# Attention scores rebuilt as three 64-row products per component, with a hi/lo layout for the Q and K scratch, and merged DMAs in the attention phase

A Trainium2 kernel in Tile, reviewed for correctness before it was run.

## The reference

~~~python
import math
import jax, jax.numpy as jnp
from jax import lax
import numpy as np
D_MODEL = 1024
BATCH = 1
SEQ = 1024
DEPTH = 2
CTX_LEN = 256
GRID_W = 64
N_MIXERS = 3
EPS = 1e-6
D_FF = 4 * D_MODEL
ATTN_HEADS = 8
ATTN_HD = D_MODEL // ATTN_HEADS // 2
ATTN_VD = 2 * ATTN_HD
QK_COLS = ATTN_HEADS * 2 * ATTN_HD
V_COLS = ATTN_HEADS * ATTN_VD
Q_BLOCK = 128
ROPE_BASE = 10000.0
S5_GROUP = 16
S5_GROUPS = D_MODEL // S5_GROUP
S5_STATE = 64
S5_CHUNK = 128
LRU_BW = 256
LRU_WIDTH = ((4 * D_MODEL // 3 + LRU_BW - 1) // LRU_BW) * LRU_BW
LRU_BLOCKS = LRU_WIDTH // LRU_BW
LRU_C = 8.0
CONV_W = 4
CONV_LEFT = 2
kernel_name = "hybrid_diffattn_s5_rglru_ctxprefix"
def rmsnorm(x, g):
    xf = x.astype(jnp.float32)
    y = xf * lax.rsqrt(jnp.mean(xf * xf, axis=-1, keepdims=True) + EPS)
    return (y * g.astype(jnp.float32)).astype(x.dtype)
def _linear_combine(left, right):
    a_l, b_l = left
    a_r, b_r = right
    return a_l * a_r, a_r * b_l + b_r
def axial_rope(row, col):
    n_freq = ATTN_HD // 4
    inv = ROPE_BASE ** (-jnp.arange(n_freq, dtype=jnp.float32) / n_freq)
    ang = jnp.concatenate([row[:, None].astype(jnp.float32) * inv,
                           col[:, None].astype(jnp.float32) * inv], axis=-1)
    return jnp.cos(ang), jnp.sin(ang)
def apply_rope(t, cos, sin):
    half = ATTN_HD // 2
    tf = t.astype(jnp.float32)
    t1, t2 = tf[..., :half], tf[..., half:]
    cs = cos[:, None, None, :]
    sn = sin[:, None, None, :]
    out = jnp.concatenate([t1 * cs - t2 * sn, t1 * sn + t2 * cs], axis=-1)
    return out.astype(t.dtype)
def diff_attention(h_lat, h_ctx, w_qkv, w_o, lam_vecs, subln_g, lambda_init, rope, need_ctx):
    bsz, seq, _ = h_lat.shape
    cos, sin = rope
    scale = ATTN_HD ** -0.5
    def heads_qk(t):
        return t.reshape(t.shape[0], t.shape[1], ATTN_HEADS, 2, ATTN_HD)
    def heads_v(t):
        return t.reshape(t.shape[0], t.shape[1], ATTN_HEADS, ATTN_VD)
    q_l, k_l, v_l = jnp.split(jnp.einsum('btd,de->bte', h_lat, w_qkv), [QK_COLS, 2 * QK_COLS], axis=-1)
    q_l = apply_rope(heads_qk(q_l), cos, sin) * scale
    k_l = apply_rope(heads_qk(k_l), cos, sin)
    k_c, v_c = jnp.split(jnp.einsum('btd,de->bte', h_ctx, w_qkv[:, QK_COLS:]), [QK_COLS], axis=-1)
    k_c, v_c = heads_qk(k_c), heads_v(v_c)
    k_all = jnp.concatenate([k_c, k_l], axis=1)
    v_all = jnp.concatenate([v_c, heads_v(v_l)], axis=1)
    lf = lam_vecs.astype(jnp.float32)
    lam = jnp.exp(jnp.sum(lf[0] * lf[1])) - jnp.exp(jnp.sum(lf[2] * lf[3])) + lambda_init
    def attend(q, k, v):
        s = jnp.einsum('bqhcd,bkhcd->bhcqk', q, k).astype(jnp.float32)
        p = jax.nn.softmax(s, axis=-1)
        w = p[:, :, 0] - lam * p[:, :, 1]
        o = jnp.einsum('bhqk,bkhe->bqhe', w.astype(v.dtype), v)
        return rmsnorm(o, subln_g) * (1.0 - lambda_init)
    n_blocks = seq // Q_BLOCK
    qb = jnp.moveaxis(q_l.reshape(bsz, n_blocks, Q_BLOCK, ATTN_HEADS, 2, ATTN_HD), 1, 0)
    o_l = lax.map(lambda qq: attend(qq, k_all, v_all), qb)
    o_l = jnp.moveaxis(o_l, 0, 1).reshape(bsz, seq, V_COLS)
    y_lat = jnp.einsum('bte,ed->btd', o_l, w_o)
    y_ctx = None
    if need_ctx:
        q_c = heads_qk(jnp.einsum('btd,de->bte', h_ctx, w_qkv[:, :QK_COLS])) * scale
        o_c = attend(q_c, k_c, v_c).reshape(bsz, h_ctx.shape[1], V_COLS)
        y_ctx = jnp.einsum('bte,ed->btd', o_c, w_o)
    return y_lat, y_ctx
def s5_discretize(a_re, a_im, b_re, b_im, log_dt):
    lam = lax.complex(a_re.astype(jnp.float32), a_im.astype(jnp.float32))
    dt = jnp.exp(log_dt.astype(jnp.float32))[:, None]
    lam_bar = jnp.exp(lam * dt)
    b_mat = lax.complex(b_re.astype(jnp.float32), b_im.astype(jnp.float32))
    b_bar = ((lam_bar - 1.0) / lam)[..., None] * b_mat
    return lam_bar, b_bar
def s5_scan(u, lam_bar, b_bar, c_mat, h0):
    bsz, t_len, _ = u.shape
    n_chunks = t_len // S5_CHUNK
    ug = u.astype(jnp.float32).reshape(bsz, n_chunks, S5_CHUNK, S5_GROUPS, S5_GROUP)
    ug = jnp.moveaxis(ug, 1, 0)
    a = jnp.broadcast_to(lam_bar, (bsz, S5_CHUNK, S5_GROUPS, S5_STATE))
    def step(h, uc):
        bu = jnp.einsum('gpc,btgc->btgp', b_bar, uc.astype(jnp.complex64))
        a_cum, hs = lax.associative_scan(_linear_combine, (a, bu), axis=1)
        hs = hs + a_cum * h[:, None]
        y = jnp.real(jnp.einsum('gcp,btgp->btgc', c_mat, hs))
        return hs[:, -1], y
    h_last, ys = lax.scan(step, h0, ug)
    return jnp.moveaxis(ys, 0, 1).reshape(bsz, t_len, D_MODEL), h_last
def s5_mixer(h_lat, h_ctx, a_re, a_im, b_re, b_im, c_re, c_im, log_dt, d_skip, w_glu, need_ctx):
    bsz = h_lat.shape[0]
    lam_f, b_f = s5_discretize(a_re[0], a_im[0], b_re[0], b_im[0], log_dt[0])
    lam_b, b_b = s5_discretize(a_re[1], a_im[1], b_re[1], b_im[1], log_dt[1])
    c_f = lax.complex(c_re[0].astype(jnp.float32), c_im[0].astype(jnp.float32))
    c_b = lax.complex(c_re[1].astype(jnp.float32), c_im[1].astype(jnp.float32))
    zeros = jnp.zeros((bsz, S5_GROUPS, S5_STATE), jnp.complex64)
    y_cf, h_cf = s5_scan(h_ctx, lam_f, b_f, c_f, zeros)
    y_cb, h_cb = s5_scan(h_ctx[:, ::-1], lam_b, b_b, c_b, zeros)
    y_lf, _ = s5_scan(h_lat, lam_f, b_f, c_f, h_cf)
    y_lb, _ = s5_scan(h_lat[:, ::-1], lam_b, b_b, c_b, h_cb)
    d32 = d_skip.astype(jnp.float32)
    def glu(y, h):
        g = jax.nn.gelu(y.astype(h.dtype))
        o1, o2 = jnp.split(jnp.einsum('btd,de->bte', g, w_glu), 2, axis=-1)
        return o1 * jax.nn.sigmoid(o2)
    y_lat = glu(y_lf + y_lb[:, ::-1] + d32 * h_lat.astype(jnp.float32), h_lat)
    y_ctx = glu(y_cf + y_cb[:, ::-1] + d32 * h_ctx.astype(jnp.float32), h_ctx) if need_ctx else None
    return y_lat, y_ctx
def depthwise_conv(u, w, b):
    out = lax.conv_general_dilated(u, w[:, None, :], window_strides=(1,),
                                   padding=[(CONV_LEFT, CONV_W - 1 - CONV_LEFT)],
                                   dimension_numbers=('NWC', 'WIO', 'NWC'),
                                   feature_group_count=u.shape[-1])
    return out + b
def rglru_mixer(h_lat, h_ctx, w_in, conv_w, conv_b, w_gate, b_gate, a_param, w_out, need_ctx):
    bsz = h_lat.shape[0]
    def branches(h):
        gate_in, rec_in = jnp.split(jnp.einsum('btd,de->bte', h, w_in), 2, axis=-1)
        return jax.nn.gelu(gate_in), depthwise_conv(rec_in, conv_w, conv_b)
    def gate_terms(u, d):
        t_len = u.shape[1]
        ub = u.reshape(bsz, t_len, LRU_BLOCKS, LRU_BW)
        g = jnp.einsum('btnh,knhe->kbtne', ub, w_gate[d]).reshape(2, bsz, t_len, LRU_WIDTH)
        g = g.astype(jnp.float32) + b_gate[d][:, None, None, :].astype(jnp.float32)
        r = jax.nn.sigmoid(g[0])
        ig = jax.nn.sigmoid(g[1])
        log_a = -LRU_C * r * jax.nn.softplus(-a_param[d].astype(jnp.float32))
        a = jnp.exp(log_a)
        b = jnp.sqrt(-jnp.expm1(2.0 * log_a)) * (ig * u.astype(jnp.float32))
        return a, b
    def run(ab, h0):
        a_cum, hs = lax.associative_scan(_linear_combine, ab, axis=1)
        return hs + a_cum * h0[:, None, :]
    g_c, u_c = branches(h_ctx)
    g_l, u_l = branches(h_lat)
    zeros = jnp.zeros((bsz, LRU_WIDTH), jnp.float32)
    hc_f = run(gate_terms(u_c, 0), zeros)
    hc_b = run(gate_terms(u_c[:, ::-1], 1), zeros)
    hl_f = run(gate_terms(u_l, 0), hc_f[:, -1])
    hl_b = run(gate_terms(u_l[:, ::-1], 1), hc_b[:, -1])
    y_lat = jnp.einsum('bte,ed->btd', (hl_f + hl_b[:, ::-1]).astype(g_l.dtype) * g_l, w_out)
    y_ctx = None
    if need_ctx:
        y_ctx = jnp.einsum('bte,ed->btd', (hc_f + hc_b[:, ::-1]).astype(g_c.dtype) * g_c, w_out)
    return y_lat, y_ctx
def sqrelu_mlp(h, w1, w2):
    return jnp.einsum('btf,fd->btd', jnp.square(jax.nn.relu(jnp.einsum('btd,df->btf', h, w1))), w2)
def setup_inputs(seed: int = 0) -> dict:
    key = jax.random.key(seed)
    ks = iter(jax.random.split(key, 40))
    f32 = jnp.float32
    def nrm(shape, scale):
        return jax.random.normal(next(ks), shape, f32) * scale
    n_a = len(range(0, DEPTH, N_MIXERS))
    n_b = len(range(1, DEPTH, N_MIXERS))
    n_c = len(range(2, DEPTH, N_MIXERS))
    x = nrm((BATCH, SEQ, D_MODEL), 1.0)
    c = nrm((BATCH, D_MODEL), 1.0)
    ctx = nrm((BATCH, CTX_LEN, D_MODEL), 1.0)
    c_ctx = nrm((D_MODEL,), 1.0)
    ada_w = nrm((DEPTH, D_MODEL, 6 * D_MODEL), 0.5 * D_MODEL ** -0.5)
    ada_b = nrm((DEPTH, 6 * D_MODEL), 0.01)
    norm_g = 1.0 + nrm((DEPTH, 4, D_MODEL), 0.01)
    mlp_w1 = nrm((DEPTH, D_MODEL, D_FF), D_MODEL ** -0.5)
    mlp_w2 = nrm((DEPTH, D_FF, D_MODEL), D_FF ** -0.5)
    attn_w_qkv = nrm((n_a, D_MODEL, 2 * QK_COLS + V_COLS), D_MODEL ** -0.5)
    attn_w_o = nrm((n_a, V_COLS, D_MODEL), V_COLS ** -0.5)
    attn_lambda = nrm((n_a, 4, ATTN_HD), 0.1)
    attn_subln = 1.0 + nrm((n_a, ATTN_VD), 0.01)
    s5_a_re = -0.5 + nrm((n_b, 2, S5_GROUPS, S5_STATE), 0.01)
    s5_a_im = jnp.pi * jnp.arange(S5_STATE, dtype=f32) * jnp.ones((n_b, 2, S5_GROUPS, 1), f32)
    s5_b_re = nrm((n_b, 2, S5_GROUPS, S5_STATE, S5_GROUP), (2 * S5_GROUP) ** -0.5)
    s5_b_im = nrm((n_b, 2, S5_GROUPS, S5_STATE, S5_GROUP), (2 * S5_GROUP) ** -0.5)
    s5_c_re = nrm((n_b, 2, S5_GROUPS, S5_GROUP, S5_STATE), S5_STATE ** -0.5)
    s5_c_im = nrm((n_b, 2, S5_GROUPS, S5_GROUP, S5_STATE), S5_STATE ** -0.5)
    s5_log_dt = jax.random.uniform(next(ks), (n_b, 2, S5_GROUPS), f32, math.log(1e-3), math.log(1e-1))
    s5_d = nrm((n_b, D_MODEL), 1.0)
    s5_w_glu = nrm((n_b, D_MODEL, 2 * D_MODEL), D_MODEL ** -0.5)
    lru_w_in = nrm((n_c, D_MODEL, 2 * LRU_WIDTH), D_MODEL ** -0.5)
    lru_conv_w = nrm((n_c, CONV_W, LRU_WIDTH), CONV_W ** -0.5)
    lru_conv_b = nrm((n_c, LRU_WIDTH), 0.01)
    lru_w_gate = nrm((n_c, 2, 2, LRU_BLOCKS, LRU_BW, LRU_BW), LRU_BW ** -0.5)
    lru_b_gate = nrm((n_c, 2, 2, LRU_WIDTH), 0.01)
    a0 = jax.random.uniform(next(ks), (n_c, 2, LRU_WIDTH), f32, 0.9, 0.999)
    s = a0 ** (1.0 / LRU_C)
    lru_a_param = jnp.log(s) - jnp.log1p(-s)
    lru_w_out = nrm((n_c, LRU_WIDTH, D_MODEL), LRU_WIDTH ** -0.5)
    return {"x": x, "c": c, "ctx": ctx, "c_ctx": c_ctx,
            "ada_w": ada_w, "ada_b": ada_b, "norm_g": norm_g, "mlp_w1": mlp_w1, "mlp_w2": mlp_w2,
            "attn_w_qkv": attn_w_qkv, "attn_w_o": attn_w_o, "attn_lambda": attn_lambda, "attn_subln": attn_subln,
            "s5_a_re": s5_a_re, "s5_a_im": s5_a_im, "s5_b_re": s5_b_re, "s5_b_im": s5_b_im,
            "s5_c_re": s5_c_re, "s5_c_im": s5_c_im, "s5_log_dt": s5_log_dt, "s5_d": s5_d, "s5_w_glu": s5_w_glu,
            "lru_w_in": lru_w_in, "lru_conv_w": lru_conv_w, "lru_conv_b": lru_conv_b, "lru_w_gate": lru_w_gate,
            "lru_b_gate": lru_b_gate, "lru_a_param": lru_a_param, "lru_w_out": lru_w_out}
def reference(x, c, ctx, c_ctx, ada_w, ada_b, norm_g, mlp_w1, mlp_w2,
              attn_w_qkv, attn_w_o, attn_lambda, attn_subln,
              s5_a_re, s5_a_im, s5_b_re, s5_b_im, s5_c_re, s5_c_im, s5_log_dt, s5_d, s5_w_glu,
              lru_w_in, lru_conv_w, lru_conv_b, lru_w_gate, lru_b_gate, lru_a_param, lru_w_out):
    seq = x.shape[1]
    rows = seq // GRID_W
    row = jnp.repeat(jnp.arange(rows), GRID_W)
    col = jnp.tile(jnp.arange(GRID_W), rows)
    rope = axial_rope(row, col)
    xc = ctx
    sc = jax.nn.silu(c)
    scc = jax.nn.silu(c_ctx)
    for i in range(DEPTH):
        need_ctx = i < DEPTH - 1
        mod_l = (jnp.einsum('bd,de->be', sc, ada_w[i]) + ada_b[i])[:, None, :]
        mod_c = jnp.einsum('d,de->e', scc, ada_w[i]) + ada_b[i]
        sh1, s1, g1, sh2, s2, g2 = jnp.split(mod_l, 6, axis=-1)
        csh1, cs1, cg1, csh2, cs2, cg2 = jnp.split(mod_c, 6, axis=-1)
        h_lat = rmsnorm(x, norm_g[i, 0]) * (1.0 + s1) + sh1
        h_ctx = rmsnorm(xc, norm_g[i, 0]) * (1.0 + cs1) + csh1
        kind, j = i % N_MIXERS, i // N_MIXERS
        if kind == 0:
            lambda_init = 0.8 - 0.6 * math.exp(-0.3 * i)
            y_lat, y_ctx = diff_attention(h_lat, h_ctx, attn_w_qkv[j], attn_w_o[j], attn_lambda[j],
                                          attn_subln[j], lambda_init, rope, need_ctx)
        elif kind == 1:
            y_lat, y_ctx = s5_mixer(h_lat, h_ctx, s5_a_re[j], s5_a_im[j], s5_b_re[j], s5_b_im[j],
                                    s5_c_re[j], s5_c_im[j], s5_log_dt[j], s5_d[j], s5_w_glu[j], need_ctx)
        else:
            y_lat, y_ctx = rglru_mixer(h_lat, h_ctx, lru_w_in[j], lru_conv_w[j], lru_conv_b[j], lru_w_gate[j],
                                       lru_b_gate[j], lru_a_param[j], lru_w_out[j], need_ctx)
        x = x + g1 * rmsnorm(y_lat, norm_g[i, 1])
        h = rmsnorm(x, norm_g[i, 2]) * (1.0 + s2) + sh2
        x = x + g2 * rmsnorm(sqrelu_mlp(h, mlp_w1[i], mlp_w2[i]), norm_g[i, 3])
        if need_ctx:
            xc = xc + cg1 * rmsnorm(y_ctx, norm_g[i, 1])
            hc = rmsnorm(xc, norm_g[i, 2]) * (1.0 + cs2) + csh2
            xc = xc + cg2 * rmsnorm(sqrelu_mlp(hc, mlp_w1[i], mlp_w2[i]), norm_g[i, 3])
    return x
_drawn_inputs = setup_inputs
def setup_inputs(seed=0):
    import zlib
    import numpy as np
    out = dict(_drawn_inputs(seed))
    spreads = {}
    factors = {'norm_g': 7.039, 'attn_lambda': 3.057, 'attn_subln': 8.0, 's5_a_re': 8.0}
    for name, (base, spread) in spreads.items():
        noise = np.random.default_rng([zlib.crc32(name.encode()), seed]).standard_normal(out[name].shape)
        drawn = base * np.exp(spread * noise) if base else spread * noise
        out[name] = __import__('jax').numpy.asarray(drawn.astype(out[name].dtype))
    for name, factor in factors.items():
        out[name] = (out[name] * factor).astype(out[name].dtype)
    return out
~~~

## The kernel before

This version passed the check below.

Parts that the change does not touch are left out, as marked.

~~~python
import numpy as np
import concourse.bass as bass
import concourse.tile as tile
from concourse import mybir
F32 = mybir.dt.float32
F32R = mybir.dt.float32r
I32 = mybir.dt.int32
AF = mybir.ActivationFunctionType
ALU = mybir.AluOpType
AX = mybir.AxisListType
KB = 256
EPS = 1e-6
TILE_KW = {"schedule_with_timeline_sim": True}
def rope_tables():
    inv = np.float32(10000.0) ** (-np.arange(16, dtype=np.float32) / np.float32(16))
    tok = np.arange(1024)
    ang = np.concatenate(
        [(tok // 64).astype(np.float32)[:, None] * inv, (tok % 64).astype(np.float32)[:, None] * inv], 1
    )
    cos, sin = np.cos(ang).astype(np.float32), np.sin(ang).astype(np.float32)
    order = tok.reshape(4, 32, 4, 2).transpose(0, 3, 2, 1).reshape(-1)
    cos, sin = cos[order].T, sin[order].T
    return np.concatenate([cos] * 4, 0), np.concatenate([-sin, sin, -sin, sin], 0)
TWO_PI = 2.0 * np.pi
PI_IN = float(np.float32(3.1415925))
CW = [6.28125, float(np.float32(TWO_PI - 6.28125)), float(TWO_PI - 6.28125 - float(np.float32(TWO_PI - 6.28125)))]
LN2 = [0.693359375, float(np.log(2.0) - 0.693359375)]
MAGIC = 12582912.0
PHASE = float(np.float32(2.0**32 / TWO_PI))
UNPHASE = float(np.nextafter(np.float32(TWO_PI / 2.0**32), np.float32(0)))
CONSTS = {
    "dmask": np.tile(np.eye(16, dtype=np.float32), (8, 1)),
# ... lines 33 to 52 left out
class Prog:
# ... lines 54 to 64 left out
    def fv(self, off, *dims):
        return self.view(self.F, off, dims)
    def rv(self, off, *dims):
        return self.view(self.R, off, dims)
    def hv(self, off, *dims):
# ... lines 70 to 72 left out
    def bank(self, i, n=512):
        return self.PS[:, i * 512 : i * 512 + n]
    def step(self, n=1):
        while n and self.bg:
# ... lines 77 to 97 left out
    def mm3(self, out, ah, al, bh, bl, first, last, **kw):
        mm = self.nc.tensor.matmul
        mm(out, ah, bh, start=first, stop=False, **kw)
        mm(out, ah, bl, start=False, stop=False, **kw)
        mm(out, al, bh, start=False, stop=last, **kw)
    def split(self, hi, lo, src, lo_eng=None):
        self.nc.scalar.activation(hi, src, AF.Copy)
# ... lines 105 to 115 left out
    def setup(self):
        nc, I = self.nc, self.I
        c = self.cst
        self.ident = c.tile([128, 128], F32, name="ident")
        self.dma(self.ident, I["ident"])
        stat = c.tile([128, 16, 4], F32, name="stat")
        self.stat = Ring([stat[:, i, :] for i in range(16)])
        self.mhalf = c.tile([128, 10], F32, name="mhalf")
        nc.gpsimd.memset(self.mhalf, -0.5)
        rows, rows2, rows3 = self.fv(0, 128), self.fv(0.5, 128)[0:96], self.fv(1, 128)[0:64]
        self.modc = c.tile([128, 2, 6, 2, 8], F32, name="modc")
        self.ng = c.tile([128, 2, 4, 8], F32, name="ng")
        self.scT = scT = c.tile([128, 48], F32, name="scT")
        self.adat = c.tile([128, 256], F32, name="adat")
        self.r8 = c.tile([128, 128], F32, name="r8")
        tl = c.tile([128, 4, 10], F32, name="tl")
        self.tl = Ring([tl[:, i] for i in range(4)])
        nc.vector.memset(scT, 0.0)
        self.act_set("silu_and_others")
        self.dma(rows[0:8, :], I["c"].rearrange("o (k p) -> (o k) p", p=128))
        self.dma(rows[8:16, :], I["c_ctx"].rearrange("(k p) -> k p", p=128))
        b = self.misc.next()
        nc.tensor.transpose(b[:, 0:16], rows[0:16, :], self.ident[0:16, 0:16])
        nc.scalar.activation(
            scT[:, 0:16].rearrange("p (k m) -> p m k", m=2),
# ... lines 141 to 188 left out
    def ada_half_load(self, ws, l, seg, half):
        c0 = 1024 * seg + 512 * half
        for kk, w in enumerate(ws):
            self.dma(w, self.I["ada_w"][l].rearrange("(k p) n -> p k n", p=128)[:, 2 * kk : 2 * kk + 2, c0 : c0 + 512])
    def ada_half_products(self, ws, l, seg, half, acc, t=None):
        nc = self.nc
# ... lines 195 to 211 left out
    def rows_out(self, l, acc):
# ... lines 213 to 217 left out
        yield
    def row_bc(self, dst, l, seg, m):
        self.dma(dst, self.rowd[l, seg, m].partition_broadcast(128))
    def tile_dma(self, dram, i, slot, store=False):
        d = dram[1] if i >= 8 else dram[0]
# ... lines 223 to 237 left out
    G_TOK = (512, 512, 256)
    G_TILES = ((0, 1, 2, 3), (4, 5, 6, 7), (8, 9))
# ... lines 240 to 243 left out
    def to_feature(self, tiles, A, B, hi, lo, banks, tmps, k, eng=None, act=False):
        nc = self.nc
        b = banks.next()
        n = 128 * len(tiles)
        for i, t in enumerate(tiles):
            nc.tensor.transpose(b[:, 128 * i : 128 * i + 128], t[:, 128 * k : 128 * k + 128], self.ident)
        t = tmps.next()[:, 0:n]
# ... lines 251 to 256 left out
    PAIRS = ((0, 1), (2, 3), (4,))
# ... lines 258 to 268 left out
    def phase_v(self):
# ... lines 270 to 273 left out
        A, B = self.modc[:, 0, 1], self.modc[:, 0, 0]
        banks = [Ring([self.bank(i) for i in b]) for b in ((4, 6), (4, 6, 7), (4, 6, 7))]
        proj = Ring([self.bank(i) for i in range(4)])
        wr = [(self.rv(51 - 8 * i, 2, 512), self.rv(55 - 8 * i, 2, 512)) for i in range(4)]
        wt = [(hi[:, j], lo[:, j]) for hi, lo in wr for j in range(2)]
        wq = I["attn_w_qkv"][0].rearrange("(k p) n -> p k n", p=128)
        stg = Ring([self.rv(x, 2, 512) for x in (19, 23)])
        def load(ring, nb, order=range(4)):
            raws = [ring.next() for _ in order]
# ... lines 283 to 292 left out
        def product(b, g, i, k, ks=range(8)):
            hh, hl = (t[:, k, 128 * i : 128 * i + 128] for t in self.hT[g])
            self.mm3(b, hh, hl, wt[k][0], wt[k][1], k == ks[0], k == ks[-1])
        def out(b, nb, g, i):
            kt = (2 + 4 * g + i) if g < 2 else i
# ... lines 298 to 327 left out
        for nb in range(2):
            for n, (g, i) in enumerate(tok[4 * (1 - nb) :]):
                if nb == 0 and n < 2:
                    for k in range(4 * n, 4 * n + 4):
# ... lines 332 to 351 left out
        raw = shaped(self.raw.next(), (8, 128))
        self.dma(raw, wq[:, :, 1024 * T + 128 * h : 1024 * T + 128 * h + 128])
        wt = []
        def split(half):
            hi, lo = self.wr.next()
            self.split(hi, lo, raw[:, 4 * half : 4 * half + 4], self.nc.gpsimd)
            wt.extend((hi[:, j], lo[:, j]) for j in range(4))
            return wt
        return split
    def proj_group(self, h, T, g, wt):
        nc = self.nc
        n, c0 = self.G_TOK[g], (256, 768, 0)[g]
        b = self.qb.next()[:, 0:n]
        scale = 1.0 if T else -0.125
        t = slice(c0 - 256, c0 + 256)
        hT = self.hT[g]
        q, sw, qc, s = self.rq, self.rs, self.rc, self.stg[:, :, 0:n]
        def product(k):
            return lambda: self.mm3(b, wt[k][0], wt[k][1], hT[0][:, k], hT[1][:, k], k == 0, k == 7)
        def out():
            dst = self.Kd if T else self.Qd
            for c in range(2):
                self.dma(dst[h % 2, c, :, c0 : c0 + n].rearrange("(l r) n -> r l n", l=2),
                         s[64 * c : 64 * c + 64].bitcast(F32))
        def direct():
            nc.scalar.activation(s[:, 0], b, AF.Copy, scale=scale)
            nc.vector.scalar_tensor_tensor(s[:, 1], b, scale, s[:, 0].bitcast(F32), ALU.mult, ALU.subtract)
            out()
        def evac():
            nc.scalar.activation(q, b, AF.Copy, scale=scale)
            nc.vector.scalar_tensor_tensor(qc, b, scale, self.cosT[:, t], ALU.mult, ALU.mult)
            for j in range(4):
                self.dma(sw[32 * j : 32 * j + 32], q[32 * (j ^ 1) : 32 * (j ^ 1) + 32])
        def sine():
            nc.gpsimd.tensor_tensor(sw, sw, self.sinT[:, t], ALU.mult)
        def add():
            nc.vector.tensor_tensor(qc, qc, sw, ALU.add)
        def store():
            self.split(s[:, 0], s[:, 1], qc)
            out()
        return [product(k) for k in range(8)], [direct] if g == 2 else [evac, None, sine, add, store]
    def lam_setup(self):
        nc, I = self.nc, self.I
        t, pr = self.fv(0, 256), self.fv(1, 2, 64)
        self.dma(t, I["attn_lambda"].rearrange("o a b -> o (a b)").to_broadcast((128, 256)))
        t4 = shaped(t, (2, 2, 64))
        nc.vector.tensor_tensor(pr, t4[:, :, 0], t4[:, :, 1], ALU.mult)
        st = self.lamc = self.cst.tile([128, 12], F32, name="lamc")
        nc.vector.tensor_reduce(st[:, 0:2], pr, AX.X, ALU.add)
        nc.scalar.activation(st[:, 2:4], st[:, 0:2], AF.Exp)
        nc.scalar.activation(st[:, 4:6], st[:, 2:4], AF.Ln)
        nc.vector.tensor_tensor(st[:, 4:6], st[:, 0:2], st[:, 4:6], ALU.subtract)
        nc.vector.tensor_scalar(st[:, 4:6], st[:, 4:6], 1.0, None, ALU.add)
        nc.vector.tensor_tensor(st[:, 2:4], st[:, 2:4], st[:, 4:6], ALU.mult)
        nc.vector.tensor_tensor(st[:, 6:7], st[:, 3:4], st[:, 2:3], ALU.subtract)
        nc.vector.tensor_scalar(st[:, 6:7], st[:, 6:7], -0.2, None, ALU.add)
        self.neglam = st[:, 6:7]
        self.dma(st[:, 7:8], I["attn_subln"].rearrange("o e -> e o"))
        nc.vector.tensor_scalar(st[:, 7:8], st[:, 7:8], 0.8, None, ALU.mult)
        self.sg = st[:, 7:8]
        self.ones = st[:, 8:9]
        nc.vector.memset(self.ones, 1.0)
    def scores(self, u, Q, K):
        mm = self.nc.tensor.matmul
        if u == 0:
            for t in range(2):
                for c in range(2):
                    o = self.PS[:, 512 * t + 256 * c : 512 * t + 256 * c + 256]
                    for r in range(2):
                        mm(o, Q[:, c, r, 128 * t : 128 * t + 128], K[c][:, 0:256], start=r == 0, stop=r == 1)
            return
        qs = slice(128 * ((u - 1) % 2), 128 * ((u - 1) % 2) + 128)
        for c in range(2):
            for k0, k1 in (((0, 512), (512, 1024), (1024, 1280)), ((0, 256), (256, 768), (768, 1280)))[c]:
                for r in range(2):
                    mm(self.PS[:, 1280 * c + k0 : 1280 * c + k1], Q[:, c, r, qs], K[c][:, k0:k1], start=r == 0, stop=r == 1)
    def maxima(self, u, p, sm):
        ts = self.nc.vector.tensor_scalar
        if u == 0:
            for t in range(2):
                for c in range(2):
                    i = 512 * t + 256 * c
                    ts(p[c][:, 256 * t : 256 * t + 256], self.PS[:, i : i + 256], 1.0, None, ALU.mult, ALU.min,
                       accum_out=sm[:, 2 * t + c : 2 * t + c + 1])
        else:
            for c in range(2):
                ts(p[c], self.PS[:, 1280 * c : 1280 * c + 1280], 1.0, None, ALU.mult, ALU.min, accum_out=sm[:, c : c + 1])
    def exps(self, u, c, p, sm, s0, sn):
        nc = self.nc
        if u == 0:
            for t in range(2):
                x = p[c][:, 256 * t : 256 * t + 256]
                nc.scalar.activation(x, x, AF.Exp, bias=sm[:, 2 * t + c : 2 * t + c + 1], scale=-1.0,
                                     accum_out=(sn if c else s0)[:, t : t + 1])
        else:
            nc.scalar.activation(p[c], p[c], AF.Exp, bias=sm[:, c : c + 1], scale=-1.0,
                                 accum_out=sn[:, 0:1] if c else s0[:, u + 1 : u + 2])
    def combine(self, u, p, s0, sn):
        v = self.nc.vector
        for t in range(2 if u == 0 else 1):
            q = t if u == 0 else u + 1
            v.reciprocal(sn[:, 2:3], sn[:, t : t + 1])
            v.scalar_tensor_tensor(sn[:, 3:4], s0[:, q : q + 1], sn[:, 2:3], self.neglam, ALU.mult, ALU.mult)
            k = slice(256 * t, 256 * t + 256) if u == 0 else slice(0, 1280)
            v.scalar_tensor_tensor(p[0][:, k], p[1][:, k], sn[:, 3:4], p[0][:, k], ALU.mult, ALU.add)
    def w_part(self, u, w, n, tb):
        if u == 0:
# ... lines 459 to 462 left out
            return shaped(tb, (2, 256)), self.wT[0][:, 0:2], self.wT[1][:, 0:2]
        k0, k1 = ((0, 4), (4, 6), (6, 10))[n]
        for kt in range(k0, k1):
            self.nc.tensor.transpose(tb[:, 128 * (kt - k0) : 128 * (kt - k0) + 128],
                                     w[:, 128 * kt : 128 * kt + 128], self.ident)
        qs = slice(128 * ((u - 1) % 2), 128 * ((u - 1) % 2) + 128)
        return shaped(tb[:, 0 : 128 * (k1 - k0)], (k1 - k0, 128)), self.wT[0][:, k0:k1, qs], self.wT[1][:, k0:k1, qs]
    def w_evac(self, tb, hi, lo, direct):
        nc = self.nc
# ... lines 472 to 483 left out
    AHEAD = {0: ((1, 2), (1, 0)), 2: ((1, 1),), 3: ((0, 2),), 5: ((0, 0),), 7: ((0, 1),)}
    def b_start(self):
        self.rq, self.rs, self.rc = self.fv(0, 512), self.fv(2, 512), self.fv(4, 512)
        self.cosT, self.sinT = self.wv(8, 1024), self.wv(12, 1024)
        self.raw = Ring([self.wv(0, 1024), self.wv(4, 1024)])
        self.wr = Ring([(self.rv(4 * i, 4, 128), self.rv(4 * i + 2, 4, 128)) for i in range(3)])
        self.stg = self.rv(12, 2, 512)
        self.qb = Ring([self.bank(i) for i in (4, 5)])
        splits = [self.proj_weights(0, 1), self.proj_weights(0, 0)]
# ... lines 493 to 498 left out
            for g in (2, 0, 1):
                products, rest = self.proj_group(0, T, g, wt)
                for f in products:
                    f()
                for f in post:
                    f()
                rest[0]()
                post = rest[2:]
                yield
        for f in post:
            f()
    def phase_b(self):
        nc, mm = self.nc, self.nc.tensor.matmul
        p0 = Ring([self.view(self.F1, 5 * i, (1280,)) for i in range(2)])
        p1 = self.view(self.F1, 10, (1280,))
        self.wraw = Ring([self.view(self.F1, 15 + 2 * i, (512,)) for i in range(3)])
        o = self.fv(6, 256)
        sq = self.adat
        self.raw = Ring([self.wv(0, 1024)])
        Kr = Ring([self.view(self.R1, 5 * i, (1280,)) for i in range(3)])
        Vr = Ring([self.rv(36 + 5 * i, 10, 128) for i in range(3)] + [self.view(self.R1, 15, (10, 128))])
        Qr = Ring([self.rv(51 + 4 * i, 2, 2, 256) for i in range(2)])
        self.wT = self.rv(16, 10, 256), self.rv(26, 10, 256)
        pb = self.bank(6)
        loaded = {}
        def load_k(h, c):
            K = loaded[h, "k", c] = self.rv(0, 1280) if (h, c) == (7, 1) else Kr.next()
            for k0, k1 in ((0, 256), (256, 1280)):
                self.dma(K[:, k0:k1].bitcast(F32), self.Kd[h % 2, c, :, k0:k1])
        def load_v(h):
            V = loaded[h, "v"] = Vr.next(), Vr.next()
            for j in range(2):
                self.dma(V[j].bitcast(F32), self.Vd[h, j])
        def load_q(h, pair):
            Q = Qr.next()
            cols = slice(256 * pair, 256 * pair + 256)
            self.dma(Q[:, :, 0].bitcast(F32), self.Qd[h % 2, :, :, cols].rearrange("c r n -> r c n"))
            for hl in range(2):
                self.dma(Q[64 * hl : 64 * hl + 64, :, 1].bitcast(F32),
                         self.Qd[h % 2, :, 64 - 64 * hl : 128 - 64 * hl, cols].rearrange("c r n -> r c n"))
            loaded[h, pair] = Q
        def values(h, pair):
            V = loaded[h, "v"]
            last = 2 if pair == 0 else 10
            for kt in range(last):
                self.mm3(pb[:, 0:256], V[0][:, kt], V[1][:, kt], self.wT[0][:, kt], self.wT[1][:, kt],
                         kt == 0, kt == last - 1)
        hst = self.fv(7, 3, 8, 10)
        def pair_out(h, pair):
            d = o7[pair % 2] if h == 7 else o
            nc.scalar.activation(d, pb[:, 0:256], AF.Copy)
            nc.gpsimd.tensor_tensor(sq, d, d, ALU.mult)
            if h < 7:
                self.dma(self.od[h, :, 256 * pair : 256 * pair + 256], d)
        def pair_sums(h, pair):
            for i in range(2):
                mm(pb[:, 256 + i : 257 + i], sq[:, 128 * i : 128 * i + 128], self.ones, start=True, stop=True)
            nc.scalar.activation(hst[:, 1, h, 2 * pair : 2 * pair + 2], pb[:, 256:258], AF.Copy)
        def norm_calc(h, q0=0, q1=10):
            tmp, v, rs = (hst[:, j, h, q0:q1] for j in range(3))
            nc.vector.tensor_tensor(tmp, tmp, tmp, ALU.mult)
# ... lines 560 to 572 left out
        def norm_pair(h, pair):
            nc.vector.scalar_tensor_tensor(nob, nob, self.sg, nrb, ALU.mult, ALU.mult)
            self.split(nhi, nlo, nob, nc.gpsimd)
            for j, t in enumerate((nhi, nlo)):
                self.dma(self.on[h, j, :, 256 * pair : 256 * pair + 256], t.bitcast(F32))
        cols7 = ((2, 0), (0, 0), (0, 256), (1, 0), (1, 256))
        buf6 = [(nob, nrb), (self.wv(6, 256), self.wv(7, 256))]
# ... lines 580 to 584 left out
        def norm6(u):
            for (ob, rb), pair in zip(buf6, pairs6[u]):
                g, c0 = cols7[pair]
                nc.vector.scalar_tensor_tensor(ob, ob, self.sg, rb, ALU.mult, ALU.mult)
                self.split(self.oT[g][0][:, 6, c0 : c0 + 256], self.oT[g][1][:, 6, c0 : c0 + 256], ob, nc.gpsimd)
        o7 = [self.fv(1 + i, 256) for i in range(2)]
        diag, ones = self.fv(3, 2, 128), self.fv(0, 128)
        def norm7(pair):
            b = pb[:, 256:512]
            newton = norm_calc(7, 2 * pair, 2 * pair + 2)
            g, c0 = cols7[pair]
            def diagonals():
                newton()
# ... lines 598 to 600 left out
            def norm():
                mm(b, ones, diag.rearrange("p a b -> p (a b)"), start=True, stop=True)
                t = o7[pair % 2]
                nc.vector.scalar_tensor_tensor(t, t, self.sg, b, ALU.mult, ALU.mult)
                self.split(self.oT[g][0][:, 7, c0 : c0 + 256], self.oT[g][1][:, 7, c0 : c0 + 256], t, nc.gpsimd)
            return diagonals, norm
        wsums, wt6 = Ring([self.wv(0, 512), self.wv(2, 512)]), []
        wregs = [(self.view(t, x, (2, 512)), self.view(t, x + 4, (2, 512))) for t, x in ((self.R1, 0), (self.R, 8), (self.R, 36))]
        wraw6 = [shaped(self.wv(x, 1024), (2, 512)) for x in (0, 8, 12)]
        def wload6(j):
            wo = self.I["attn_w_o"][0].rearrange("(k p) n -> p k n", p=128)
            self.dma(wraw6[j], wo[:, 2 * j : 2 * j + 2, 0:512])
        def wsplit6(j):
            hi, lo = wregs[j]
            self.split(hi, lo, wraw6[j], nc.gpsimd)
            wt6.extend((hi[:, i], lo[:, i]) for i in range(2))
        def beside7(u):
            if u == 0:
                self.oT = self.hgroups()
                nc.vector.memset(ones, 1.0)
            if u < 2:
                wsplit6(u + 1)
            for g, k0, k1 in {0: ((2, 0, 6),), 1: ((0, 0, 3),), 2: ((0, 3, 6),), 3: ((1, 0, 3),), 4: ((1, 3, 6),)}.get(u, ()):
                c0 = (256, 768, 0)[g]
                for k in range(k0, k1):
                    for j in range(2):
                        self.dma(self.oT[g][j][:, k].bitcast(F32), self.on[k, j, :, c0 : c0 + self.G_TOK[g]])
        def wo_group(i):
            g = 2 if i > 7 else i // 4
            c0 = 128 * (i - self.G_TILES[g][0])
            b = self.bank(i - 6 if 6 < i < 8 else 7)
            def product(k):
                hh, hl = (t[:, k, c0 : c0 + 128] for t in self.oT[g])
                return lambda: self.mm3(b, hh, hl, wt6[k][0], wt6[k][1], k == 0, k == 5)
            def out():
                wsum = wsums.next()
                nc.scalar.activation(wsum, b, AF.Copy)
                self.dma(self.wod[i], wsum)
            return [product(k) for k in range(6)], [out]
        wo_order = [8, 9] + list(range(8))
        self.qb = Ring([self.bank(7)])
        load_k(0, 0)
        load_k(0, 1)
        load_q(0, 0)
        load_q(0, 1)
        load_v(0)
        units = [(h, u) for h in range(8) for u in range(9)]
        prev, todo, sums, post, tail, run7 = None, [], [], [], [], []
# ... lines 649 to 659 left out
        with self.manual():
            for n in range(72 + 5):
# ... lines 662 to 671 left out
                if front:
                    K = loaded[h, 'k', 0], loaded[h, 'k', 1]
                    pair = (u + 1) // 2
                    Q = loaded[h, pair]
# ... lines 676 to 798 left out
    def s5_prep(self):
# ... lines 800 to 866 left out
        yield
        def to_cols(rows, T, c0, n):
            for i in range(0, n, 4):
                b = self.misc.next()
                m = min(4, n - i)
                for j in range(m):
                    nc.tensor.transpose(b[:, 128 * j : 128 * j + 128],
                                        rows[:, i + j].rearrange("p a b -> p (a b)"), self.ident)
                nc.scalar.activation(T[:, :, c0 + i : c0 + i + m], b[:, 0 : 128 * m].rearrange("p (c x) -> p x c", c=m),
                                     AF.Copy)
                yield
        r1, T, tmp = fv(8.5, 16, 2, 64), fv(16.5, 128, 32), fv(6.5, 8, 64)
        def rotate():
            for c in (slice(0, 8), slice(8, 16)):
                ts(tmp, r1[:, c, 1], -1.0, None, ALU.mult)
                v.tensor_copy(r1[:, c, 1], r1[:, c, 0])
# ... lines 883 to 919 left out
        T = fv(23.5, 128, 34)
        for m in (1, 2, 4):
            src = slice(1, 1 + m)
            dst = slice(1 + m, 1 + 2 * m)
            fr, fi = bcast(pr[:, m], 1, m), bcast(pi[:, m], 1, m)
            ta, tb = fv(36.5, m, 2, 64), fv(38.5, m, 2, 64)
            tt(ta, pr[:, src], fr, ALU.mult)
            tt(tb, pi[:, src], fi, ALU.mult)
            tt(pr[:, dst], ta, tb, ALU.subtract)
            tt(ta, pr[:, src], fi, ALU.mult)
            tt(tb, pi[:, src], fr, ALU.mult)
            tt(pi[:, dst], ta, tb, ALU.add)
            yield
        for j, p in enumerate((pr, pi)):
            w = T[:, :, 9 * j : 9 * j + 9].rearrange("p (d g) i -> p d g i", d=2)
            x = T[:, :, 18 + 8 * j : 26 + 8 * j].rearrange("p (d g) i -> p d g i", d=2)
# ... lines 936 to 952 left out
    def s5_tables(self, o, w, acc, acc2):
# ... lines 954 to 966 left out
        def load(i):
            x0 = 4 * todo[i]
            for dst, src in zip(ins[i % 3], (self.tpd, self.tcd, self.tbd)):
                self.dma(dst, src[:, x0 : x0 + 4])
        def matrices(i):
            (tp, tc_, tb_), W, XT, q = ins[i % 3], Wr[i % 2], XTr[i % 2], todo[i]
# ... lines 973 to 982 left out
        def products(i):
# ... lines 984 to 988 left out
            X = shaped(self.recd[q % 16][:, 768 * d : 768 * d + 768], (4, 192))
# ... lines 990 to 995 left out
            if q % 2:
                for j in range(4):
                    dst = self.kd[x0 - 4 : x0 + 4].rearrange("(y j) c n -> j c y n", j=4)[j]
                    self.dma(dst, Ks[32 * j : 32 * j + 16])
        def lags(c):
            ys = slice(2 * c, 2 * c + 2)
            kk = k.rearrange("p y m c -> p y (m c)")
            self.dma(kk[:, :, 0:128], kv[1][:, ys])
# ... lines 1004 to 1028 left out
    def s5_phases(self, o):
# ... lines 1030 to 1047 left out
        A = self.fv(o, 128, 10).bitcast(I32)
# ... lines 1049 to 1056 left out
    def phase_c(self):
# ... lines 1058 to 1060 left out
        G = [self.fv(44, 1024), self.fv(48, 1024)]
        xs = Ring([self.wv(0, 1024), self.wv(4, 1024), self.fv(52, 1024)])
        wr = Ring([self.rv(4 * i, 2, 512) for i in range(12)])
        x0 = (I["x"][0], I["ctx"][0])
        A, B = self.modc[:, 0, 4], self.modc[:, 0, 3]
# ... lines 1066 to 1099 left out
        for nb in range(2):
# ... lines 1101 to 1108 left out
            for g in order:
                for i in self.G_TILES[g]:
                    y = yb.next()
                    i0 = 128 * (i - self.G_TILES[g][0])
                    hh, hl = (x[:, :, i0 : i0 + 128] for x in self.oT[g])
                    k0 = 0 if nb else 6
                    for k in range(k0, 8):
                        self.mm3(y, hh[:, k], hl[:, k], wt[k][0], wt[k][1], k == k0, k == 7)
                    if nb == 0:
                        nc.vector.tensor_tensor(t[i][:, 0:512], t[i][:, 0:512], y, ALU.add)
# ... lines 1119 to 1125 left out
    PRODUCTS = (("A11", "B11", "P"), ("S1", "T1", "R"), ("S2", "T2", "P"), ("S4", "B22", "R"), ("S3", "T3", "P"),
                ("A12", "B21", "Q"), ("A22", "T4", "P"))
    def second_group(self, feature, tmps, off):
# ... lines 1129 to 1131 left out
        def sums(k):
# ... lines 1133 to 1140 left out
            self.split(self.T[2][0][:, k], self.T[2][1][:, k], t1)
        self.T = {j: (self.rv(off + 16 * j - 16, 4, 512), self.rv(off + 16 * j - 8, 4, 512)) for j in (1, 2, 3)}
        self.stages([lambda k=k, f=f: f(k) for i in range(4) for k, f in ((i, one), (i + 4, one), (i, sums))])
    def blocks(self):
        B = {}
        for g, t in enumerate(self.hT):
            for k in range(2):
                B[f"B{k + 1}{g + 1}"] = tuple(x[:, 4 * k : 4 * k + 4] for x in t)
# ... lines 1149 to 1167 left out
    def load1(self, l, f, ring):
        w1 = self.I["mlp_w1"][l].rearrange("(k p) n -> p k n", p=128)
        raws = [ring.next() for _ in range(2)]
        for c, r in enumerate(raws):
            self.dma(shaped(r, (4, 128)), w1[:, 4 * c : 4 * c + 4, 128 * f : 128 * f + 128])
        return raws
# ... lines 1174 to 1218 left out
    def down(self, y, acc, hid, w, first, parts=1):
        nc = self.nc
        for nb in range(2):
            n = slice(512 * nb, 512 * nb + 512)
            for j, (h, lo) in enumerate(hid):
                self.mm3(y[:, n], h, lo, w[j][0][:, n], w[j][1][:, n], j == 0, j == len(hid) - 1)
        if first:
# ... lines 1226 to 1230 left out
    HEAD = 6
    def hid_out(self, f, g, t):
        self.dma(self.hidd[g][f], t)
    def mlp0_head(self):
        B = self.B = self.blocks()
        raw, ring = Ring([self.wv(8 + 2 * i, 512) for i in range(4)]), Ring([self.rv(48 + 4 * i, 2, 512) for i in range(4)])
        mb = Ring([self.bank(i) for i in (4, 7, 0, 1, 2, 3)])
        tmps = Ring([self.fv(32 + 2 * i, 512) for i in range(4)])
        for gs in ((2, 0), (1,)):
            if 1 in gs:
                self.advance()
            for f in range(self.HEAD):
                w = [self.halves(r, ring.next()) for r in self.load1(0, f, raw)]
                for g in gs:
                    n = self.G_TOK[g]
                    b, t = mb.next()[:, 0:n], tmps.next()[:, 0:n]
                    self.conventional(b, w, B, g)
# ... lines 1248 to 1251 left out
    def mlp0_up(self):
        B, fu = self.B, lambda off, n: self.view(self.FU, off, (n,))
        raw = Ring([self.wv(2 * i, 512) for i in range(8)])
        ring = Ring([self.rv(48 + 4 * i, 2, 512) for i in range(4)] + [self.view(self.R3, 4 * i, (2, 512)) for i in range(7)])
        acc, mb = self.bank(3), Ring([self.bank(i) for i in (0, 1, 2, 4, 5, 6, 7)])
        self.raw = Ring([fu(22 + 4 * i, 1024) for i in range(2)])
# ... lines 1258 to 1274 left out
    def mlp0_start(self):
# ... lines 1276 to 1283 left out
        self.yacc = [self.fv(4 * i, 1024) for i in range(10)]
        self.yb = Ring([self.PS[:, x : x + 1024] for x in (2048, 3072, 0)])
        self.bg = [self.s5_phases(40), self.s5_tables(40, 0, self.bank(3), self.bank(2))]
        self.w2 = {}
# ... lines 1288 to 1297 left out
    def load_hid(self, q, g):
        for j, (h, lo) in enumerate(self.hid_at(q, g)):
            r = self.hraw.next()[:, 0 : self.G_TOK[g]]
            self.dma(r, self.hidd[g][4 * q + j])
            self.split(h, lo, r)
    def mlp0_group(self, q, g, after):
        for n, i in enumerate(self.G_TILES[g]):
            tk = slice(128 * n, 128 * n + 128)
            hid = [(h[:, tk], lo[:, tk]) for h, lo in self.hid_at(q, g)]
            self.down(self.yb.next(), self.yacc[i], hid, self.w2[q], q == 0)
# ... lines 1308 to 1332 left out
    def mlp0_rows(self, m):
        rd = lambda x: self.view(self.RD, x, (1024,)).bitcast(F32)
        rows = [self.wv(12, 1024), rd(24), rd(28)] if m else [self.wv(x, 1024) for x in (0, 4, 8)]
        for t, (l, seg) in zip(rows, ((0, 5), (1, 1), (1, 0))):
            self.row_bc(t, l, seg, m)
        self.m0rows = rows
    def mlp0_done(self, i):
        fns = self.m0_tile(i)
# ... lines 1341 to 1354 left out
    def transposed(self, pr, q):
        y = self.fv(8 * pr, 2, 1024).rearrange("p s (g c) -> p g s c", c=16)[:, 16 * q : 16 * q + 16]
        c0 = 0 if pr == 4 else 32 + 32 * pr
        self.nc.vector.transpose(self.u_view()[:, 16 * q : 16 * q + 16, c0 : c0 + 32], y)
    def m0_tile(self, i):
        nc = self.nc
        v, pool = nc.vector, nc.gpsimd
        G, A, B = self.m0rows
        y, junk = self.yacc[i], self.PS[:, 1024:2048]
        x, w = self.m0_buffers(i)
        st = self.tl.next()
# ... lines 1366 to 1393 left out
    def s5(self):
        nc = self.nc
        v, act, pool, mm = nc.vector, nc.scalar, nc.gpsimd, nc.tensor.matmul
        U = self.u_view()
        ggs = [self.view(self.U, 48, (8, 8, 16)), self.fv(38, 8, 8, 16)]
# ... lines 1399 to 1432 left out
        def xbank(n, d, j):
            b = 1024 * ((4 * n + 2 * d + j) % 3)
            return self.PS[:, b : b + 1024]
        def inputs(n, d):
            X = slots[n % 2][0] if n else shaped(x_first, (2, 4, 192))
            cols = slice(0, 160) if d == 0 else slice(32, 192)
            for j in range(2):
                b = xbank(n, d, j)
                for i in range(4):
                    o = 512 * (i // 2) + 160 * (i % 2)
                    mm(b[:, o : o + 160], X[:, d, i, 64 * j : 64 * j + 128], U[:, 4 * n + i, cols], start=True, stop=True)
        def rotate(n, d):
            (Ps, Pc), (t1, t2) = phs[(2 * n + d) % 3], ts[d][n % 2]
            for j, (t, P) in enumerate(((t1, Pc), (t2, Ps))):
                b = xbank(n, d, j)
                x = bass.AP(b.tensor, b.offset + (159 if d else 0),
# ... lines 1449 to 1562 left out
    def glu(self):
# ... lines 1564 to 1566 left out
        G = self.fv(32, 1024)
# ... lines 1568 to 1601 left out
    def glu_done(self, g, y1, G, xs, tmps, tb):
        nc = self.nc
        A, B = self.modc[:, 1, 4, 0], self.modc[:, 1, 3, 0]
# ... lines 1605 to 1626 left out
    RUNS = ((0, True), (1, True), (0, False), (1, False), (0, False), (1, True), (0, False))
    def mlp1_up(self):
# ... lines 1629 to 1637 left out
        B = self.blocks()
# ... lines 1639 to 1682 left out
    def mlp1_start(self):
# ... lines 1684 to 1691 left out
        for s in range(2):
            self.mlp1_prep(s)
    def w2_block(self, dst, fp, j, h):
        f = 2 * fp + j
        self.dma(dst, self.I["mlp_w2"][1, 128 * f : 128 * f + 128, 512 * h : 512 * h + 512])
# ... lines 1697 to 1724 left out
    def mlp1_down(self):
# ... lines 1726 to 1728 left out
        C = [self.view(self.F5, 4 * i, (1024,)) for i in range(8)]
# ... lines 1730 to 1793 left out
    def run(self):
        tc = self.tc
        pool = lambda name, **kw: tc.tile_pool(name=name, bufs=1, **kw)
        with pool("cst") as self.cst, pool("psp", space=bass.MemoryType.PSUM) as psp, \
             pool("drp", space=bass.MemoryType.DRAM) as drp, pool("hp") as hp:
            dt = lambda name, *shape: drp.tile(list(shape), F32, name=name)
            self.PS = psp.tile([128, 4096], F32, name="PS")
# ... lines 1801 to 1810 left out
            self.phd, self.ptd = dt("phd", 128, 128), drp.tile([128, 13 * KB], I32, name="ptd")
# ... lines 1812 to 1814 left out
            self.H = hp.tile([128, 80 * KB], F32R, name="H")
            self.W = hp.tile([128, 16 * KB], F32, name="W")
            self.raw = Ring([self.wv(4 * i, 1024) for i in range(4)])
            self.misc = Ring([self.bank(i) for i in range(6, 8)])
            with pool("r0") as rp, pool("fc") as cp:
                self.R, self.F = rp.tile([128, 59 * KB], F32R, name="R0"), cp.tile([128, 8 * KB], F32, name="FC")
                with pool("f0") as fp:
                    self.F0 = fp.tile([128, 41 * KB], F32, name="F0")
# ... lines 1823 to 1827 left out
                with pool("r1") as rp, pool("f1") as fp:
                    self.R1, self.F1 = rp.tile([128, 20 * KB], F32R, name="R1"), fp.tile([128, 21 * KB], F32, name="F1")
# ... lines 1830 to 1835 left out
            with pool("rt") as rp:
                self.R = rp.tile([128, 64 * KB], F32R, name="RT")
                with pool("f2") as fp:
                    self.F = fp.tile([128, 56 * KB], F32, name="F2")
# ... lines 1840 to 1845 left out
                with pool("r3") as rp, pool("fu") as fp:
                    self.R3, self.FU = rp.tile([128, 28 * KB], F32R, name="R3"), fp.tile([128, 30 * KB], F32, name="FU")
                    self.mlp0_up()
            with pool("fd") as fp:
                self.F = fp.tile([128, 56 * KB], F32, name="FD")
                with pool("rd") as rp:
                    self.RD = rp.tile([128, 64 * KB], F32R, name="RD")
                    self.mlp0_start()
                    self.mlp0_down()
                with pool("u") as up:
                    self.U = up.tile([128, 62 * KB], F32, name="U")
# ... lines 1857 to 1863 left out
            with pool("r4") as rp, pool("f4") as fp:
                self.R, self.F = rp.tile([128, 76 * KB], F32R, name="R4"), fp.tile([128, 46 * KB], F32, name="F4")
# ... lines 1866 to 1870 left out
            with pool("k1") as k1, pool("k3") as k3, pool("f5") as fp, pool("r5") as rp:
                self.K1, self.K3 = k1.tile([128, 32 * KB], F32, name="K1"), k3.tile([128, 32 * KB], F32, name="K3")
                self.F5, self.R5 = fp.tile([128, 32 * KB], F32, name="F5"), rp.tile([128, 20 * KB], F32R, name="R5")
# ... lines 1874 to 1886 left out
INS = ["x", "c", "ctx", "c_ctx", "ada_w", "ada_b", "norm_g", "mlp_w1", "mlp_w2", "attn_w_qkv", "attn_w_o",
       "attn_lambda", "attn_subln", "s5_a_re", "s5_a_im", "s5_b_re", "s5_b_im", "s5_c_re", "s5_c_im",
       "s5_log_dt", "s5_d", "s5_w_glu"]
def kernel(**inputs):
# ... lines 1891 to 1894 left out
    for name, a in [(n, inputs[n]) for n in INS] + list(CONSTS.items()):
        a = np.ascontiguousarray(a)
        arrays["in_" + name] = a
        aps[name] = nc.dram_tensor("in_" + name, a.shape, mybir.dt.from_np(a.dtype), kind="ExternalInput").ap()
    out = nc.dram_tensor("out_x", (1, 1024, 1024), F32, kind="ExternalOutput").ap()
# ... lines 1900 to 1904 left out
~~~

## The change

The scores of the two attention components are computed on the two 64-partition halves of the PE array, as hi·hi + hi·lo + lo·hi, in place of two full-height products over stacked hi and lo rows. Matmuls of the two components alternate and write different PSUM banks, so the row tiles can run side by side. Qd and Kd now hold hi and lo as separate 128-row planes. That lets one DMA store a projection and one DMA load a Q pair without a swapped copy; separately, one DMA per half now fetches several heads of the normalised output.

~~~diff
--- before.py
+++ after.py
@@ -369,11 +369,9 @@
         def product(k):
             return lambda: self.mm3(b, wt[k][0], wt[k][1], hT[0][:, k], hT[1][:, k], k == 0, k == 7)
         def out():
             dst = self.Kd if T else self.Qd
-            for c in range(2):
-                self.dma(dst[h % 2, c, :, c0 : c0 + n].rearrange("(l r) n -> r l n", l=2),
-                         s[64 * c : 64 * c + 64].bitcast(F32))
+            self.dma(dst[h % 2, :, :, c0 : c0 + n].rearrange("l p n -> p l n"), s.bitcast(F32))
         def direct():
             nc.scalar.activation(s[:, 0], b, AF.Copy, scale=scale)
             nc.vector.scalar_tensor_tensor(s[:, 1], b, scale, s[:, 0].bitcast(F32), ALU.mult, ALU.subtract)
             out()
@@ -410,28 +408,31 @@
         nc.vector.tensor_scalar(st[:, 7:8], st[:, 7:8], 0.8, None, ALU.mult)
         self.sg = st[:, 7:8]
         self.ones = st[:, 8:9]
         nc.vector.memset(self.ones, 1.0)
+    TERMS = ((0, 0), (0, 1), (1, 0))
     def scores(self, u, Q, K):
         mm = self.nc.tensor.matmul
+        def both(qs, keys, outs):
+            for n, (i, j) in enumerate(self.TERMS):
+                for c in range(2):
+                    rows = slice(64 * c, 64 * c + 64)
+                    k0, k1 = keys[c]
+                    mm(self.PS[:, outs[c] : outs[c] + k1 - k0], Q[rows, i, qs], K[j][rows, k0:k1],
+                       start=n == 0, stop=n == 2)
         if u == 0:
             for t in range(2):
-                for c in range(2):
-                    o = self.PS[:, 512 * t + 256 * c : 512 * t + 256 * c + 256]
-                    for r in range(2):
-                        mm(o, Q[:, c, r, 128 * t : 128 * t + 128], K[c][:, 0:256], start=r == 0, stop=r == 1)
+                both(slice(128 * t, 128 * t + 128), ((0, 256), (0, 256)), (512 * t, 1024 + 512 * t))
             return
         qs = slice(128 * ((u - 1) % 2), 128 * ((u - 1) % 2) + 128)
-        for c in range(2):
-            for k0, k1 in (((0, 512), (512, 1024), (1024, 1280)), ((0, 256), (256, 768), (768, 1280)))[c]:
-                for r in range(2):
-                    mm(self.PS[:, 1280 * c + k0 : 1280 * c + k1], Q[:, c, r, qs], K[c][:, k0:k1], start=r == 0, stop=r == 1)
+        for keys in (((0, 512), (256, 768)), ((1024, 1280), (768, 1280)), ((512, 1024), (0, 256))):
+            both(qs, keys, (keys[0][0], 1280 + keys[1][0]))
     def maxima(self, u, p, sm):
         ts = self.nc.vector.tensor_scalar
         if u == 0:
             for t in range(2):
                 for c in range(2):
-                    i = 512 * t + 256 * c
+                    i = 512 * t + 1024 * c
                     ts(p[c][:, 256 * t : 256 * t + 256], self.PS[:, i : i + 256], 1.0, None, ALU.mult, ALU.min,
                        accum_out=sm[:, 2 * t + c : 2 * t + c + 1])
         else:
             for c in range(2):
@@ -516,9 +517,9 @@
         sq = self.adat
         self.raw = Ring([self.wv(0, 1024)])
         Kr = Ring([self.view(self.R1, 5 * i, (1280,)) for i in range(3)])
         Vr = Ring([self.rv(36 + 5 * i, 10, 128) for i in range(3)] + [self.view(self.R1, 15, (10, 128))])
-        Qr = Ring([self.rv(51 + 4 * i, 2, 2, 256) for i in range(2)])
+        Qr = Ring([self.rv(51 + 2 * i, 2, 256) for i in range(2)])
         self.wT = self.rv(16, 10, 256), self.rv(26, 10, 256)
         pb = self.bank(6)
         loaded = {}
         def load_k(h, c):
@@ -531,12 +532,9 @@
                 self.dma(V[j].bitcast(F32), self.Vd[h, j])
         def load_q(h, pair):
             Q = Qr.next()
             cols = slice(256 * pair, 256 * pair + 256)
-            self.dma(Q[:, :, 0].bitcast(F32), self.Qd[h % 2, :, :, cols].rearrange("c r n -> r c n"))
-            for hl in range(2):
-                self.dma(Q[64 * hl : 64 * hl + 64, :, 1].bitcast(F32),
-                         self.Qd[h % 2, :, 64 - 64 * hl : 128 - 64 * hl, cols].rearrange("c r n -> r c n"))
+            self.dma(Q.bitcast(F32), self.Qd[h % 2, :, :, cols].rearrange("l p n -> p l n"))
             loaded[h, pair] = Q
         def values(h, pair):
             V = loaded[h, "v"]
             last = 2 if pair == 0 else 10
@@ -621,11 +619,11 @@
             if u < 2:
                 wsplit6(u + 1)
             for g, k0, k1 in {0: ((2, 0, 6),), 1: ((0, 0, 3),), 2: ((0, 3, 6),), 3: ((1, 0, 3),), 4: ((1, 3, 6),)}.get(u, ()):
                 c0 = (256, 768, 0)[g]
-                for k in range(k0, k1):
-                    for j in range(2):
-                        self.dma(self.oT[g][j][:, k].bitcast(F32), self.on[k, j, :, c0 : c0 + self.G_TOK[g]])
+                for j in range(2):
+                    self.dma(self.oT[g][j][:, k0:k1].bitcast(F32),
+                             self.on[k0:k1, j, :, c0 : c0 + self.G_TOK[g]].rearrange("k p n -> p k n"))
         def wo_group(i):
             g = 2 if i > 7 else i // 4
             c0 = 128 * (i - self.G_TILES[g][0])
             b = self.bank(i - 6 if 6 < i < 8 else 7)
~~~

## The check

The check is the build for the chip, then a run in the instruction-level simulator with its race detector on. The run must end, and the outputs must be finite and agree with the reference within bounds. The ways it can end:

A. it passes
B. a data race: two accesses to the same memory (SBUF, PSUM or DRAM) that nothing orders, a PSUM bank conflict among them
C. a semaphore race: a wait that different increments can meet, or an increment or clear that is not ordered with a wait and can change what the wait sees
D. deadlock or hang: instructions wait on each other for ever, whether the build finds the cycle, the simulator stops, or the run times out
E. NaN or inf turns up in an output or on the way
F. wrong values: finite, but they differ from the reference by more than the check allows
G. a read of memory that was never written or still holds another tile's data, or an access out of bounds
H. the build refuses the kernel: no space, an operand or instruction that the hardware rules do not allow, or a check of the builder such as low-precision accumulation
I. the chip stops the program with an error

## The review, before the run

**Scratch layout (Kd, Qd).** The projection output has partition 64c + r, because `wq` columns `1024*T + 128*h` onward are component-major. `s` is `[128, 2, n]` with hi/lo in the middle. The new store `dst[h % 2, :, :, c0 : c0 + n].rearrange("l p n -> p l n")` makes dim 1 hi/lo and dim 2 (c, r). The DRAM extents stay 2 × 2 × 128 × 1280. `load_k(h, c)` keeps its body, so its second index now selects hi or lo. `scores` reads `K[j][rows, k0:k1]` that way. `load_q` reads the same planes into `[128, 2, 256]`, used as `Q[rows, i, qs]`. Writer and readers agree.

**SBUF.** `Qr` at `51 + 2*i` covers KiB 51–53 and 53–55, inside the former 51–59. The Kr ring is unchanged. Slot reuse after `scores(h, 8)` is no earlier than before, since K[0] and K[1] were already read in every unit. Reads and refills are views of tracked tiles and keep their trace positions.

**PSUM, u > 0.** The three `both` calls write:
- c0 0–512 (bank 0) and c1 1536–2048 (bank 3);
- c0 1024–1280 (bank 2) and c1 2048–2560 (bank 4);
- c0 512–1024 (bank 1) and c1 1280–1536 (bank 2).

Together they cover 0–1280 for each component, and no matmul crosses a bank. Within a call the two open groups are always in different banks.

Bank 2 is shared, but c0's group has its `stop` at the end of call 2, before c1's `start` in call 3. The Trainium skill's page "PSUM — Partial Sum Buffer" says a start clears written-bits over the bank and keeps the data, so the finished c0 scores survive.

That page also warns against two row tiles writing one bank together. The bank 4 product and the next c0 product lie between the two uses of bank 2. The c1 product that fills bank 2 must follow a 512-column product on its own row tile, while c0's last bank 2 product has only 256 columns.

**PSUM, u == 0.** Outputs go to `512*t` and `1024 + 512*t`, which are banks 0 and 2, then 1 and 3. `maxima` reads `512 * t + 1024 * c`, which matches. Banks 2 and 3 are newly used in this unit. If the omitted code kept a transpose there across `scores(0)`, values would be lost. Every other unit already fills banks 0–4, `pb` is bank 6 and `qb` is bank 7, so a transpose bank inside 2–3 is unlikely.

**Matmul rules.** lhsT is `[64, 128]` and rhs `[64, ≤512]`; both start at partition 0 or 64, and the output starts at partition 0. The skill's page "TensorE: Matmul & The Clock Gate" takes the row tile from the operands' start partition, so 64 is legal. No tile position is passed, so the builder must derive it for F32R. This is the place that deserves the least trust, because nothing shown runs an F32R product from partition 64.

**Numerics.** The old r = 0 and r = 1 products gave four terms, lo·lo included. The new sum drops lo·lo, as `mm3` does for every projection. If hi keeps about 12 bits, the loss is near 2^-24 of the product. On scores of order 50 to a few hundred, that is about 1e-5 in the exponent. The -0.125 scale, the min and the `scale=-1.0` in `exps` are untouched.

**Merged output loads.** `oT[g][j][:, k0:k1]` is `[128, k1-k0, n]`, and the source `on[k0:k1, j, :, …]` rearranged to `p k n` has the same shape. k stops at 6, so only heads written by `norm_pair` are read. The calls stay where they were, so a wider overlap test can only add waits on earlier stores.

**Ordering and hangs.** No manual semaphore is added. Each dependency points back in trace order, so no cycle appears. Every score column that `maxima` reads is written first.

Chances: A 85%, B 3%, C 1%, D 1%, E 1%, F 3%, G 1%, H 4%, I 1%.

Forecast: A

## The result

The version failed with a data race.

~~~text
PsumBankConflict: PSUM bank conflict (core 0): PE WRITE(PS_66) and the earlier PE WRITE(PS_66) both use PSUM bank 2, partitions 0-31, and nothing orders them: the earlier instruction is PE instruction #1097 and engine PE is only synchronized with PE instructions through #1062. PSUM collision: two Tensor Engine matmuls from different row tiles (stationary operands at SBUF partitions 0 and 64, tiling mode 64x128) write the same PSUM bank quadrant (partitions 0-127 and 0-127) without ordering. The PE array runs different row tiles of one tiling mode concurrently; on trn2 this is NRT error 1004 (PSUM_COLLISION) at 4 or more fp32 columns per matmul and silently wrong sums at 1-2 columns. Order the two with a semaphore wait, or put them on different banks. (neuron-cc's scheduler fences such pairs, in a pass concourse does not run; Tile serializes the accesses to each PSUM bank.)
Prior Instruction I-1924 :  PE Matmult out=[dt.float32@PS_66_set+1024:[[4096, 128], [1, 256]]] in=[dt.float32r@R1_1811_set+1024:[[5120, 64], [1, 256]], dt.float32r@R0_105_set+13824:[[15104, 64], [1, 128]]] start_tensor_calc=False stop_tensor_calc=True tile_size=(64, 128) tile_position=(0, 0) 
Current Instruction I-1927 :  PE Matmult out=[dt.float32@PS_66_set+1280:[[4096, 128], [1, 256]]] in=[dt.float32r@R1_1811_set+327680:[[5120, 64], [1, 256]], dt.float32r@R0_105_set+980224:[[15104, 64], [1, 128]]] start_tensor_calc=True stop_tensor_calc=False tile_size=(64, 128) tile_position=(64, 0) 
~~~

## The repair

A later version passed the same check. Against the failing version:

~~~diff
--- before.py
+++ after.py
@@ -418,20 +418,23 @@
                     rows = slice(64 * c, 64 * c + 64)
                     k0, k1 = keys[c]
                     mm(self.PS[:, outs[c] : outs[c] + k1 - k0], Q[rows, i, qs], K[j][rows, k0:k1],
                        start=n == 0, stop=n == 2)
         if u == 0:
             for t in range(2):
                 both(slice(128 * t, 128 * t + 128), ((0, 256), (0, 256)), (512 * t, 1024 + 512 * t))
             return
         qs = slice(128 * ((u - 1) % 2), 128 * ((u - 1) % 2) + 128)
-        for keys in (((0, 512), (256, 768)), ((1024, 1280), (768, 1280)), ((512, 1024), (0, 256))):
-            both(qs, keys, (keys[0][0], 1280 + keys[1][0]))
+        keys = (((1024, 1280), (256, 768)), ((0, 512), (768, 1280)), ((512, 1024), (0, 256)))
+        for n, k in enumerate(keys):
+            if n == 2:
+                self.nc.tensor.drain()
+            both(qs, k, (k[0][0], 1280 + k[1][0]))
     def maxima(self, u, p, sm):
         ts = self.nc.vector.tensor_scalar
         if u == 0:
             for t in range(2):
                 for c in range(2):
                     i = 512 * t + 1024 * c
                     ts(p[c][:, 256 * t : 256 * t + 256], self.PS[:, i : i + 256], 1.0, None, ALU.mult, ALU.min,
                        accum_out=sm[:, 2 * t + c : 2 * t + c + 1])
         else:
~~~

## Why

The cause is the split into two row tiles in `scores`, combined with a PSUM layout kept from the older code. `rows = slice(64 * c, 64 * c + 64)` starts component 0 at SBUF partition 0 and component 1 at partition 64. The tool prints `tile_position=(0, 0)` and `tile_position=(64, 0)`, both with `tile_size=(64, 128)`.

Each component has 1280 fp32 columns, which is two and a half banks of 512. Component 0 fills columns 0–1280 and component 1 fills 1280–2560. Bank 2 (columns 1024–1536) therefore holds the end of one and the start of the other.

For u > 0 the second call of `both` has keys `((1024, 1280), (768, 1280))`, with outputs at 1024 (bank 2) and 2048 (bank 4). The third has `((512, 1024), (0, 256))`, with outputs at 512 (bank 1) and 1280 (bank 2). Within a call the matmuls alternate c0, c1 over three terms. Around the boundary the order is:

- I-1924: c0, last term of call 2, columns 1024–1280, `stop_tensor_calc=True`.
- next: c1, last term of call 2, bank 4.
- next: c0, first term of call 3, bank 1.
- I-1927: c1, first term of call 3, columns 1280–1536, `start_tensor_calc=True`.

The operand addresses agree. I-1924 reads Q lo with K hi at column 1024, which is term (1, 0). I-1927 reads Q hi with K hi at column 0, starting at partition 64, which is term (0, 0). The two write disjoint columns of one bank, on all 128 partitions, from different row tiles. The tool says PE "is only synchronized with PE instructions through #1062", and the earlier write is #1097. No wait or drain separates them, and program order on PE does not count between row tiles of one tiling mode that write the same bank quadrant.

The previous version had the same shared bank 2, but its products used full 128-partition operands, so no second row tile existed.

The repair's effective line is `self.nc.tensor.drain()` before the third call. A drain waits until PE is idle, so every bank 2 write of component 0 has finished before component 1 writes there. That orders the accesses in fact, so it is a cure. The new `keys` order moves component 0's bank 2 columns to the first call, a whole call earlier. By itself it adds no ordering, so it should not satisfy the tool (not run). The drain with the old key order should also suffice, since the drain would still lie between the two writes (not run).

The case u == 0 is untouched by the repair and needs nothing: its calls use banks 0 and 2, then 1 and 3. The merged DMAs and the dropped lo·lo term are unrelated; the Q and K layout matters here in that it puts component 1 at partition 64.

The evidence does not settle why no wait was generated although the message says Tile serializes each bank. The unit loop stands inside `with self.manual():`, and the definition of `manual` is left out. The message printed names one conflict, but every unit with u > 0 has the same boundary.

## On a chip

This kind of fault does harm: the Trainium skill's page "PSUM — Partial Sum Buffer" reports that two concurrent TensorE writes from different row tiles into one bank and quadrant end in error 1004 at four or more fp32 columns, and here each has 256. Whether this pair would overlap in time is not shown: I-1927 comes three matmuls later, behind a 512-column product on its own row tile.

## The review in hindsight

The review found the hazard and then dismissed it. It listed bank 2 as shared and recalled that the skill page "also warns against two row tiles writing one bank together". It closed the point with: "The c1 product that fills bank 2 must follow a 512-column product on its own row tile, while c0's last bank 2 product has only 256 columns."

That is an estimate of durations, not an ordering. It assumed that program order plus a likely time gap is enough. The page quotes the vendor that software must ensure synchronization between row tiles, and the check included a race detector, which looks for a wait or drain. In the changed lines there is neither between the second and third call of `both`. Asking which instruction orders the last write at column 1024 before the first at column 1280 would have found nothing shown.

The earlier step "c0's group has its `stop` at the end of call 2" concerns written-bits only and orders nothing between row tiles. The least trust went to the derivation of the tile position for F32R, which worked: the message shows `tile_position=(64, 0)`. Case B received 3%.

## What to carry to other kernels

When a matmul is split over row tiles, list every PSUM bank that products from different starting partitions write, across consecutive groups as well as inside one. Outputs of two and a half banks per component, packed without a gap, share a bank, and disjoint columns there do not help. For each bank quadrant that different row tiles of one tiling mode share, name the wait or drain between the two writers; there program order on PE and an estimated time gap are not an ordering. A layout that was safe with full-height products must be checked again once row tiles come in.
